# A change to a kernel

A Trainium2 kernel in Tile. Each change is traced through the code before it is run; then its result is given, and at the end why.

## The inputs

From the reference program:

~~~python
D_MODEL = 1024
BATCH = 1
SEQ = 512
DEPTH = 2
MEM_LEN = 256
GRID_W = 64
CHUNK = 128
Q_BLOCK = 128
EPS = 1e-6
GM_GROUPS = 4
GM_GROUP_DIM = 128
GM_WIDTH = GM_GROUPS * GM_GROUP_DIM
HEAD_DIM = 64
N_Q_HEADS = 8
N_KV_HEADS = 2
Q_PER_KV = N_Q_HEADS // N_KV_HEADS
ATT_WIDTH = N_Q_HEADS * HEAD_DIM
KV_WIDTH = N_KV_HEADS * HEAD_DIM
ROPE_THETA = 10000.0
MIX_WIDTH = GM_WIDTH + ATT_WIDTH
IN_WIDTH = 2 * GM_WIDTH + ATT_WIDTH + 2 * KV_WIDTH
SPLITS = (GM_WIDTH, 2 * GM_WIDTH, 2 * GM_WIDTH + ATT_WIDTH, 2 * GM_WIDTH + ATT_WIDTH + KV_WIDTH)
X_HEADS = 4
X_HEAD_DIM = D_MODEL // X_HEADS
N_EXPERTS = 16
EC_FACTOR = 2
EXPERT_FF = 1024
kernel_name = 'hybrid_gmlp_gqa_ec_encoder'
_drawn_inputs = setup_inputs
def setup_inputs(seed: int = 0) -> dict:
    key = jax.random.key(seed)
    ks = jax.random.split(key, 24)
    def nrm(k, shape, scale):
        return jax.random.normal(k, shape, jnp.float32) * scale
    def gain(k, shape):
        return 1.0 + 0.05 * jax.random.normal(k, shape, jnp.float32)
    L, D = DEPTH, D_MODEL
    return {
        'x': nrm(ks[0], (BATCH, SEQ, D), 1.0),
        'mem': nrm(ks[1], (BATCH, MEM_LEN, D), 1.0),
        'mix_norm_g': gain(ks[2], (L, D)),
        'w_in': nrm(ks[3], (L, D, IN_WIDTH), D ** -0.5),
        'gm_v_norm_g': gain(ks[4], (L, GM_WIDTH)),
        'gm_w_s': nrm(ks[5], (L, GM_GROUPS, CHUNK, CHUNK), CHUNK ** -0.5),
        'gm_b_s': gain(ks[6], (L, GM_GROUPS, CHUNK)),
        'q_norm_g': gain(ks[7], (L, HEAD_DIM)),
        'k_norm_g': gain(ks[8], (L, HEAD_DIM)),
        'branch_norm_g': gain(ks[9], (L, 2, GM_WIDTH)),
        'w_out': nrm(ks[10], (L, MIX_WIDTH, D), MIX_WIDTH ** -0.5),
        'xattn_norm_g': gain(ks[11], (L, D)),
        'mem_norm_g': gain(ks[12], (D,)),
        'xattn_w_q': nrm(ks[13], (L, D, D), D ** -0.5),
        'xattn_w_kv': nrm(ks[14], (L, D, 2 * D), D ** -0.5),
        'xattn_w_o': nrm(ks[15], (L, D, D), D ** -0.5),
        'ffn_norm_g': gain(ks[16], (L, D)),
        'w_router': nrm(ks[17], (L, D, N_EXPERTS), D ** -0.5),
        'w_gate': nrm(ks[18], (L, N_EXPERTS, D, EXPERT_FF), D ** -0.5),
        'w_up': nrm(ks[19], (L, N_EXPERTS, D, EXPERT_FF), D ** -0.5),
        'w_down': nrm(ks[20], (L, N_EXPERTS, EXPERT_FF, D), EXPERT_FF ** -0.5),
        'final_norm_g': gain(ks[21], (D,)),
    }
def setup_inputs(seed=0):
    import zlib
    import numpy as np
    out = dict(_drawn_inputs(seed))
    spreads = {}
    factors = {'xattn_norm_g': 5.971, 'mem_norm_g': 5.861, 'ffn_norm_g': 2.703}
    for name, (base, spread) in spreads.items():
        noise = np.random.default_rng([zlib.crc32(name.encode()), seed]).standard_normal(out[name].shape)
        drawn = base * np.exp(spread * noise) if base else spread * noise
        out[name] = jnp.asarray(drawn.astype(out[name].dtype))
    for name, factor in factors.items():
        out[name] = (out[name] * factor).astype(out[name].dtype)
    return out
~~~

## The kernel

This version passes the check below.

~~~python
import math
from contextlib import ExitStack
import numpy as np
import concourse.bass as bass
import concourse.mybir as mybir
F32 = mybir.dt.float32
F32R = mybir.dt.float32r
U32 = mybir.dt.uint32
I32 = mybir.dt.int32
BF16 = mybir.dt.bfloat16
AF = mybir.ActivationFunctionType
ALU = mybir.AluOpType
AX = mybir.AxisListType
PSUM = bass.MemoryType.PSUM
P = 128
D = 1024
S = 512
L = 2
M = 256
TT = S // P
KD = D // P
NE = 16
CAP = 64
FF = 1024
NH = 8
EPS = 1e-6
def build(tc, a, out):
    nc = tc.nc
    es = ExitStack()
    ent = es.enter_context
    def pool(stack, name, bufs=1, **kw):
        return stack.enter_context(tc.tile_pool(name=name, bufs=bufs, reuse_waits="tile", **kw))
    base = pool(es, "base")
    wk = pool(es, "wk", 2)
    RD, RM = 3, (11, 15)
    ring = [None]
    ps = ent(tc.tile_pool(name="ps", bufs=4, space=PSUM))
    def bank(tag):
        return ps.tile([P, 512], F32, name=tag, tag=tag, bufs=4)
    def slot(shape, dt, nm):
        return ring[0].tile(shape, dt, name=nm, tag="w")
    def load(src, b, c):
        t = slot([P, b, c], F32, "w")
        nc.sync.dma_start(t, src)
        return t
    def split_ps(p, hi, lo, col=None):
        if col is None:
            nc.scalar.activation(hi, p, AF.Copy)
            nc.vector.tensor_tensor(lo, p, hi.bitcast(F32), op=ALU.subtract)
        else:
            nc.scalar.activation(hi, p, AF.Copy, scale=col)
            nc.vector.scalar_tensor_tensor(lo, p, col, hi.bitcast(F32), op0=ALU.mult, op1=ALU.subtract)
    def mm3(o, lh, ll, rh, rl, start, stop):
        nc.tensor.matmul(o, lh, rh, start=start, stop=False)
        nc.tensor.matmul(o, lh, rl, start=False, stop=False)
        nc.tensor.matmul(o, ll, rh, start=False, stop=stop)
    def sumsq(dst, src, n):
        j = wk.tile([P, 1024], BF16, name="junk", tag="junk", bufs=1)
        nc.scalar.activation(j[:, 0:n], src, AF.Square, accum_out=dst)
    def rstd_from(dst, ssq, n):
        sh = list(ssq.shape)
        w = 1
        for d in sh[1:]:
            w *= d
        v = wk.tile(sh, F32, name="nv", tag=f"nv{w}")
        t = wk.tile(sh, F32, name="nt", tag=f"nt{w}")
        vec = nc.vector
        vec.tensor_scalar(v, ssq, 1.0 / n, EPS, op0=ALU.mult, op1=ALU.add)
        y = dst.bitcast(I32)
        vec.tensor_scalar(y, v.bitcast(I32), 1, None, op0=ALU.arith_shift_right)
        vec.tensor_scalar(y, y, -1, 0x5F3759DF, op0=ALU.mult, op1=ALU.add)
        vec.tensor_scalar(v, v, -0.5, None, op0=ALU.mult)
        for _ in range(3):
            vec.tensor_tensor(t, dst, dst, op=ALU.mult)
            vec.tensor_tensor(t, t, v, op=ALU.mult)
            vec.scalar_tensor_tensor(dst, t, 1.5, dst, op0=ALU.add, op1=ALU.mult)
    def x_stats():
        return (wk.tile([P, TT], F32, name="ssq_x", tag="ssq_x"), wk.tile([P, TT], F32, name="r_x", tag="r_x"))
    def tsl(t):
        return slice(t * P, (t + 1) * P)
    def nosync(after, before, why):
        tc.add_manual_dep(after.ins, before.ins.name,
                          mybir.DependencyInfo(mybir.DependencyClass.NoSync, mybir.DependencyReason.DATA), reason=why)
    x = base.tile([P, TT, D], F32, name="x")
    xin = a["x"].rearrange("(t p) d -> p t d", p=P)
    for t in range(TT):
        nc.sync.dma_start(x[:, t], xin[:, t])
    ident = base.tile([P, P], F32, name="ident")
    nc.scalar.dma_start(ident, a["cst"][:, 0:P])
    cols = base.tile([P, 80], F32, name="cols")
    nc.scalar.dma_start(cols, a["cols"])
    wrt = base.tile([P, L, KD, NE], F32, name="wrt")
    nc.scalar.dma_start(wrt, a["wrt"])
    ones = base.tile([P, 1], F32, name="ones")
    nc.vector.memset(ones, 1.0)
    C_MIX, C_XAT, C_FFN, C_BR, C_MEM, C_BS = 0, 16, 32, 48, 64, 72
    def col(base_, l, k):
        return cols[:, base_ + l * 8 + k:base_ + l * 8 + k + 1]
    nc.gpsimd.tensor_tensor(wrt, wrt, cols[:, C_FFN:C_FFN + 16].rearrange("p (l k) -> p l k", l=L)[:, :, :, None]
                            .broadcast_to([P, L, KD, NE]), op=ALU.mult)
    def x_transposed(hs, t):
        for half in range(2):
            p = bank("m")
            for kk in range(4):
                k = half * 4 + kk
                nc.tensor.transpose(p[:, tsl(kk)], x[:, t, tsl(k)], ident)
            p3 = p.rearrange("p (k s) -> p k s", k=4)
            split_ps(p3, hs[half][0][:, :, tsl(t)], hs[half][1][:, :, tsl(t)])
    def aT_tiles(aTp):
        return [(aTp.tile([P, 4, S], F32R, name="ah", tag="aT"), aTp.tile([P, 4, S], F32R, name="al", tag="aT"))
                for _ in range(2)]
    def stream(wp, src, c0, width, gain=None):
        kp = 2048 // width
        n = 512 // width
        v = src.rearrange("(k p) c -> p k c", p=P)
        nk = v.shape[1]
        for k0 in range(0, nk, kp):
            wt = load(v[:, k0:k0 + kp, c0:c0 + width], kp, width)
            yield from split_w(wp, wt, k0, gain)
    def split_sb(src, hi, lo, eng):
        nc.scalar.activation(hi, src, AF.Copy)
        eng.tensor_tensor(lo, src, hi.bitcast(F32), op=ALU.subtract)
    def split_w(wp, wt, k0, gain=None, eng=None):
        kp, width = wt.shape[1], wt.shape[2]
        n = 512 // width
        for s0 in range(0, kp, n):
            hi = wp.tile([P, n, width], F32R, name="wh", tag="wh")
            lo = wp.tile([P, n, width], F32R, name="wl", tag="wl")
            for i in range(n):
                if eng is not None:
                    split_sb(wt[:, s0 + i], hi[:, i], lo[:, i], eng)
                else:
                    split_ps(wt[:, s0 + i], hi[:, i], lo[:, i],
                             None if gain is None else col(gain[0], gain[1], k0 + s0 + i))
            yield [(k0 + s0 + i, hi[:, i], lo[:, i]) for i in range(n)]
    def tok_group(wp, tag, aT, src, c0, width, evac, gain=None, post=None):
        banks = [bank(tag) for _ in range(TT)]
        nk = src.shape[0] // P
        def mm(part, t):
            for k, wh, wl in part:
                h, lo = aT[k // 4]
                mm3(banks[t][:, 0:width], h[:, k % 4, tsl(t)], lo[:, k % 4, tsl(t)], wh, wl, k == 0, k == nk - 1)
        held = []
        for part in stream(wp, src, c0, width, gain):
            if post is not None and part[-1][0] >= nk - 2 * len(part):
                held += part
                if part[-1][0] < nk - 1:
                    continue
                part = held
                for t in range(TT + 1):
                    if t < TT:
                        mm(part, t)
                        evac(t, banks[t][:, 0:width])
                    if t > 0:
                        post(t - 1)
                return
            for one in part:
                for t in range(TT):
                    mm([one], t)
        for t in range(TT):
            evac(t, banks[t][:, 0:width])
    kvs = ExitStack()
    KV = None
    mem_src = a["mem"].rearrange("(t p) d -> p t d", p=P)
    def kv_tiles():
        return KV.tile([P, KD, M], F32, name="KT"), KV.tile([P, 2, D], F32, name="V")
    rm = base.tile([P, 2], F32, name="rm")
    def mem_transposed(mem, mTh, mTl, tmp=None):
        if tmp is None:
            ssm = wk.tile([P, 2], F32, name="ssm")
            for t in range(2):
                sumsq(ssm[:, t:t + 1], mem[:, t], D)
            rstd_from(rm, ssm, D)
        for t in range(2):
            nc.gpsimd.tensor_scalar(mem[:, t], mem[:, t], rm[:, t:t + 1], None, op0=ALU.mult)
        for k2 in range(KD // 2):
            p = bank("m")
            for i in range(2):
                for t in range(2):
                    nc.tensor.transpose(p[:, tsl(i * 2 + t)], mem[:, t, tsl(2 * k2 + i)], ident)
            for i in range(2):
                k = 2 * k2 + i
                ps_ = p[:, i * M:(i + 1) * M]
                if tmp is None:
                    split_ps(ps_, mTh[:, k], mTl[:, k], col(C_MEM, 0, k))
                else:
                    raw = tmp.tile([P, M], F32, name="mraw")
                    nc.scalar.activation(raw, ps_, AF.Copy, scale=col(C_MEM, 0, k))
                    split_sb(raw, mTh[:, k], mTl[:, k], nc.gpsimd)
    def kv_stream(wp, l, q):
        return stream(wp, a["xattn_w_kv"][l], q * 512, 512)
    def k_group(wp, n, mTs, KT, parts):
        ac = [bank("acc") for _ in range(4)]
        for part in parts:
            for k, wh, wl in part:
                for c in range(4):
                    mm3(ac[c][:, 0:M], wh[:, tsl(c)], wl[:, tsl(c)], mTs[0][:, k], mTs[1][:, k], k == 0, k == KD - 1)
        for c in range(4):
            nc.scalar.copy(KT[:, n * 4 + c], ac[c][:, 0:M])
    def v_group(wp, n, mTs, V, parts):
        ac = [bank("acc") for _ in range(2)]
        for part in parts:
            for k, wh, wl in part:
                for c in range(2):
                    mm3(ac[c], mTs[0][:, k, tsl(c)], mTs[1][:, k, tsl(c)], wh, wl, k == 0, k == KD - 1)
        for c in range(2):
            nc.scalar.copy(V[:, c, n * 512:(n + 1) * 512], ac[c])
    for l in range(L):
        dense = ExitStack()
        wp = pool(dense, f"wp{l}", 3)
        aTp = pool(dense, f"aT{l}", 4)
        s2 = ExitStack()
        if l == 0:
            KV = pool(kvs, "kv", side="right")
        ring[0] = pool(s2, f"ringd{l}", RD, side="right")
        atp = pool(s2, f"atp{l}", 2)
        s1 = ExitStack()
        at = pool(s1, f"at{l}")
        hT = aT_tiles(aTp)
        ssq, rx = x_stats()
        for t in range(TT):
            sumsq(ssq[:, t:t + 1], x[:, t], D)
            x_transposed(hT, t)
        rstd_from(rx, ssq, D)
        rows = at.tile([P, 768], F32, name="rows")
        nc.sync.dma_start(rows, a["rows"][:, l])
        wsT = at.tile([P, 4, P], F32, name="wsT")
        nc.sync.dma_start(wsT, a["wsT"][:, l * 4:(l + 1) * 4])
        rp = at.tile([P, 2, 2, TT, 64], F32, name="rp")
        for i in range(2):
            nc.sync.dma_start(rp[:, i], a["rope"])
        for i in range(2):
            for j in range(2):
                o0 = 512 + (2 * i + j) * 64
                nc.gpsimd.tensor_tensor(rp[:, i, j], rp[:, i, j],
                                        rows[:, None, o0:o0 + 64].broadcast_to([P, TT, 64]), op=ALU.mult)
        w_in = a["w_in"][l]
        gmix = (C_MIX, l)
        qd = at.tile([P, TT, 8, 2, 64], F32, name="qd", tag="qd")
        kd = at.tile([P, TT, 2, 2, 64], F32, name="kd")
        vv = at.tile([P, TT, P], F32, name="vv")
        sq = wk.tile([P, TT, 10], F32, name="sq")
        def qk_in(src, dst, nh, ssq, r):
            s3 = src.rearrange("p (h d) -> p h d", h=nh)
            j = at.tile([P, 8, 64], F32, name="rj", tag="rj", bufs=2)[:, 0:nh]
            nc.scalar.activation(j, s3, AF.Square, scale=r)
            nc.vector.tensor_scalar(dst[:, :, 0], s3, r, None, op0=ALU.mult)
            nc.vector.tensor_reduce(ssq, j, axis=AX.X, op=ALU.add)
        def rope(dst, nh, i, t):
            t1 = at.tile([P, 8, 64], F32, name="rt", tag="rj", bufs=2)[:, 0:nh]
            s = dst[:, :, 0]
            s4 = s.rearrange("p h (i two) -> p h i two", two=2)
            t4 = t1.rearrange("p h (i two) -> p h i two", two=2)
            st4 = rp[:, i, 1, t].rearrange("p (i two) -> p i two", two=2)
            for o in range(2):
                nc.gpsimd.tensor_tensor(t4[:, :, :, o], s4[:, :, :, 1 - o],
                                        st4[:, None, :, o].broadcast_to([P, nh, 32]), op=ALU.mult)
            nc.vector.tensor_tensor(s, s, rp[:, i, 0, t][:, None, :].broadcast_to([P, nh, 64]), op=ALU.mult)
            nc.gpsimd.tensor_tensor(dst[:, :, 1], s, t1, op=ALU.add)
            nc.vector.tensor_tensor(s, s, t1, op=ALU.add)
        def kv_evac(t, b):
            qk_in(b[:, 0:P], kd[:, t], 2, sq[:, t, 8:10], rx[:, t:t + 1])
            nc.scalar.activation(vv[:, t], b[:, P:M], AF.Copy, scale=rx[:, t:t + 1])
        tok_group(wp, "m", hT, w_in, 1536, 256, kv_evac, gmix)
        rk = wk.tile([P, TT, 2], F32, name="rk")
        rstd_from(rk, sq[:, :, 8:10], 64)
        for t in range(TT):
            nc.vector.tensor_tensor(kd[:, t, :, 0], kd[:, t, :, 0],
                                    rk[:, t][:, :, None].broadcast_to([P, 2, 64]), op=ALU.mult)
            rope(kd[:, t], 2, 1, t)
        ks = []
        for h in range(2):
            p = bank("m")
            for t in range(TT):
                nc.tensor.transpose(p[:, tsl(t)], kd[:, t, h].rearrange("p two d -> p (two d)"), ident)
            kh = at.tile([P, S], F32R, name="kh", bufs=2)
            kl = at.tile([P, S], F32R, name="kl", bufs=2)
            split_ps(p, kh, kl)
            ks.append((kh, kl))
        tok_group(wp, "acc", hT, w_in, 1024, 512,
                  lambda t, b: qk_in(b, qd[:, t], 8, sq[:, t, 0:8], rx[:, t:t + 1]), gmix,
                  post=lambda t: rope(qd[:, t], 8, 0, t))
        qsc = wk.tile([P, TT, 8], F32, name="qsc")
        rstd_from(qsc, sq[:, :, 0:8], 64)
        nqsc = wk.tile([P, TT, 8], F32, name="nqsc")
        nc.vector.tensor_scalar(nqsc, qsc, -0.125, None, op0=ALU.mult)
        nc.vector.tensor_scalar(qsc, qsc, 0.125, None, op0=ALU.mult)
        ath = atp.tile([P, 4, S], F32R, name="ath", tag="a2")
        atl = atp.tile([P, 4, S], F32R, name="atl", tag="a2")
        sqs = at.tile([P, S], F32, name="sqs")
        last_exp = [None]
        def q_stack(h):
            p = bank("m")
            for t in range(TT):
                nc.tensor.transpose(p[:, tsl(t)], qd[:, t, h].rearrange("p two d -> p (two d)"), ident)
            qs = at.tile([P, S], F32R, name="qs", bufs=2)
            nc.scalar.activation(qs, p, AF.Copy)
            nc.vector.tensor_tensor(qs[64:128], p[64:128], qs[64:128].bitcast(F32), op=ALU.subtract)
            return qs
        def probs(h, qs, t):
            kh, kl = ks[h // 4]
            s = bank("m")
            nc.tensor.matmul(s, qs[:, tsl(t)], kh, start=True, stop=False)
            nc.tensor.matmul(s, qs[:, tsl(t)], kl, start=False, stop=True)
            m = wk.tile([P, 1], F32, name="m", bufs=4)
            nc.vector.tensor_reduce(m, s, axis=AX.X, op=ALU.max)
            nb = wk.tile([P, 1], F32, name="nb", bufs=4)
            nc.vector.tensor_tensor(nb, m, nqsc[:, t, h:h + 1], op=ALU.mult)
            pt = at.tile([P, S], F32, name="P", bufs=7)
            rs = wk.tile([P, 1], F32, name="rs", bufs=4)
            last_exp[0] = nc.scalar.activation(pt, s, AF.Exp, bias=nb, scale=qsc[:, t, h:h + 1], accum_out=rs)
            ri = wk.tile([P, 1], F32, name="ri", bufs=4)
            nc.vector.reciprocal(ri, rs)
            nc.vector.tensor_scalar(pt, pt, ri, None, op0=ALU.mult)
            return pt
        def p_transposed(Ps, kt):
            p = bank("m")
            for t in range(TT):
                nc.tensor.transpose(p[:, tsl(t)], Ps[t][:, tsl(kt)], ident)
            o = at.tile([P, S], F32, name="PT", bufs=5)
            nc.scalar.copy(o, p)
            return o
        def pv_pair(hp, PTs):
            pv = bank("m")
            kvh = hp // 2
            for kt in range(TT):
                for i in range(2):
                    nc.tensor.matmul(pv[i * 64:(i + 1) * 64], vv[:, kt, kvh * 64:(kvh + 1) * 64], PTs[i][kt],
                                     start=kt == 0, stop=kt == TT - 1)
            if hp == 0:
                nc.scalar.activation(sqs, pv, AF.Square)
            else:
                sqt = at.tile([P, S], F32, name="sqt")
                nc.scalar.activation(sqt, pv, AF.Square)
                nc.gpsimd.tensor_tensor(sqs, sqs, sqt, op=ALU.add)
            split_ps(pv, ath[:, hp], atl[:, hp], col(C_BR, l, 4 + hp))
        prev, PTs = None, []
        for h in range(NH + 1):
            cur, PT = [], []
            qs = q_stack(h) if h < NH else None
            for t in range(TT):
                if h < NH:
                    cur.append(probs(h, qs, t))
                if h > 0:
                    PT.append(p_transposed(prev, t))
            if h > 0:
                PTs.append(PT)
                if h % 2 == 0:
                    pv_pair(h // 2 - 1, PTs[-2:])
            prev = cur
        last_exp = last_exp[0]
        v = at.tile([P, TT, S], F32, name="v")
        u = at.tile([P, TT, S], F32, name="u", tag="qd")
        ssv = wk.tile([P, TT], F32, name="ssv")
        tok_group(wp, "acc", hT, w_in, 512, 512,
                  lambda t, b: nc.vector.tensor_scalar(v[:, t], b, rx[:, t:t + 1], None, op0=ALU.mult), gmix)
        def gelu(dst, src, **kw):
            g = nc.scalar.activation(dst, src, AF.Gelu_apprx_tanh, **kw)
            nosync(g, last_exp, "one table switch")
        for t in range(TT):
            gelu(v[:, t], v[:, t])
            sumsq(ssv[:, t:t + 1], v[:, t], 512)
        tok_group(wp, "acc", hT, w_in, 0, 512, lambda t, b: gelu(u[:, t], b, scale=rx[:, t:t + 1]), gmix)
        rv = wk.tile([P, TT], F32, name="rv")
        rstd_from(rv, ssv, 512)
        for t in range(TT):
            nc.vector.scalar_tensor_tensor(v[:, t], v[:, t], rv[:, t:t + 1], rows[:, 0:512],
                                           op0=ALU.mult, op1=ALU.mult)
        r_at = wk.tile([P, TT], F32, name="r_at")
        pss = bank("m")
        for t in range(TT):
            nc.tensor.matmul(pss[:, t:t + 1], sqs[:, tsl(t)], ones, start=True, stop=True)
        rstd_from(r_at, pss[:, 0:TT], 512)
        def out_proj(tag, pair, r0, n, r, post=None):
            def evac(t, b):
                xs_ = x[:, t, n * 512:(n + 1) * 512]
                nc.vector.scalar_tensor_tensor(xs_, b, r[:, t:t + 1], xs_, op0=ALU.mult, op1=ALU.add)
            tok_group(wp, tag, [pair], a["w_out"][l][r0:r0 + 512], n * 512, 512, evac, post=post)
        ssg = wk.tile([P, TT], F32, name="ssg")
        r_gm = wk.tile([P, TT], F32, name="r_gm")
        gmh = aTp.tile([P, 4, S], F32R, name="gmh", tag="aT")
        gml = aTp.tile([P, 4, S], F32R, name="gml", tag="aT")
        for g in range(4):
            mx = bank("m")
            gs = tsl(g)
            nc.tensor.matmul(mx, wsT[:, g], v[:, :, gs], start=True, stop=True)
            nc.vector.scalar_tensor_tensor(u[:, :, gs], mx.rearrange("p (t c) -> p t c", t=TT),
                                           cols[:, C_BS + l * 4 + g:C_BS + l * 4 + g + 1], u[:, :, gs],
                                           op0=ALU.add, op1=ALU.mult)
        for g in range(4):
            p = bank("m")
            for t in range(TT):
                nc.tensor.transpose(p[:, tsl(t)], u[:, t, tsl(g)], ident)
            split_ps(p, gmh[:, g], gml[:, g], col(C_BR, l, g))
        for t in range(TT):
            sumsq(ssg[:, t:t + 1], u[:, t], 512)
        rstd_from(r_gm, ssg, 512)
        s1.close()
        out_proj("acc", (ath, atl), 512, 0, r_at)
        out_proj("acc", (ath, atl), 512, 1, r_at)
        if l == 0:
            mTs = [atp.tile([P, KD, M], F32R, name="mT", tag="a2") for _ in range(2)]
            mem_transposed(load(mem_src, 2, D), *mTs)
            KT, V = kv_tiles()
        out_proj("acc", (gmh, gml), 0, 0, r_gm)
        s3 = ExitStack()
        xb = pool(s3, f"xb{l}")
        hT = [(aTp.tile([P, 4, S], F32R, name="ah", tag="aT"), aTp.tile([P, 4, S], F32R, name="al", tag="aT")),
              (xb.tile([P, 4, S], F32R, name="ah1"), xb.tile([P, 4, S], F32R, name="al1"))]
        ssq, rx = x_stats()
        def x1_done(t):
            x_transposed(hT, t)
            sumsq(ssq[:, t:t + 1], x[:, t], D)
        out_proj("acc", (gmh, gml), 0, 1, r_gm, post=x1_done)
        rstd_from(rx, ssq, D)
        xsc = wk.tile([P, TT], F32, name="xsc")
        nc.vector.tensor_scalar(xsc, rx, 1.0 / 16.0, None, op0=ALU.mult)
        nxsc = wk.tile([P, TT], F32, name="nxsc")
        nc.vector.tensor_scalar(nxsc, rx, -1.0 / 16.0, None, op0=ALU.mult)
        if l == 0:
            for n in range(2):
                k_group(wp, n, mTs, KT, kv_stream(wp, 0, n))
        qh = xb.tile([P, KD, S], F32R, name="qh")
        ql = xb.tile([P, KD, S], F32R, name="ql")
        def q_group(n):
            ac = [bank("acc") for _ in range(4)]
            for part in stream(wp, a["xattn_w_q"][l], n * 512, 512, (C_XAT, l)):
                for k, wh, wl in part:
                    h, lo = hT[k // 4]
                    for c in range(4):
                        mm3(ac[c], wh[:, tsl(c)], wl[:, tsl(c)], h[:, k % 4], lo[:, k % 4], k == 0, k == KD - 1)
            for c in range(4):
                split_ps(ac[c], qh[:, n * 4 + c], ql[:, n * 4 + c])
        def scores(hp):
            Ps = []
            kk = []
            for i in range(2):
                h = 2 * hp + i
                hi = xb.tile([P, 2, M], F32R, name="kh", bufs=2)
                lo = xb.tile([P, 2, M], F32R, name="kl", bufs=2)
                split_ps(KT[:, 2 * h:2 * h + 2], hi, lo)
                kk.append((hi, lo))
            for t in range(TT):
                s = bank("m")
                for i in range(2):
                    h = 2 * hp + i
                    for c in range(2):
                        mm3(s[:, i * M:(i + 1) * M], qh[:, 2 * h + c, tsl(t)], ql[:, 2 * h + c, tsl(t)],
                            kk[i][0][:, c], kk[i][1][:, c], c == 0, c == 1)
                m = wk.tile([P, 2], F32, name="m2", bufs=4)
                nc.vector.tensor_reduce(m, s.rearrange("p (i m) -> p i m", i=2), axis=AX.X, op=ALU.max)
                nb = wk.tile([P, 2], F32, name="nb2", bufs=4)
                nc.vector.tensor_scalar(nb, m, nxsc[:, t:t + 1], None, op0=ALU.mult)
                pt = xb.tile([P, 2, M], F32, name="P", bufs=8)
                rs = wk.tile([P, 2], F32, name="rs2", bufs=4)
                for i in range(2):
                    nc.scalar.activation(pt[:, i], s[:, i * M:(i + 1) * M], AF.Exp, bias=nb[:, i:i + 1],
                                         scale=xsc[:, t:t + 1], accum_out=rs[:, i:i + 1])
                ri = wk.tile([P, 2], F32, name="ri2", bufs=4)
                nc.vector.reciprocal(ri, rs)
                for i in range(2):
                    nc.vector.tensor_scalar(pt[:, i], pt[:, i], ri[:, i:i + 1], None, op0=ALU.mult)
                Ps.append(pt)
            return Ps
        q_group(0)
        P0 = scores(0)
        q_group(1)
        P1 = scores(1)
        if l == 0:
            for n in range(2):
                v_group(wp, n, mTs, V, kv_stream(wp, 0, 2 + n))
        oT = []
        for hp, Ps in ((0, P0), (1, P1)):
            oh = aTp.tile([P, 4, S], F32R, name="oh", tag="aT")
            ol = aTp.tile([P, 4, S], F32R, name="ol", tag="aT")
            for i in range(2):
                h = 2 * hp + i
                Vh = xb.tile([P, 2, M], F32R, name="Vh", bufs=1)
                Vl = xb.tile([P, 2, M], F32R, name="Vl", bufs=1)
                split_ps(V[:, :, h * M:(h + 1) * M], Vh, Vl)
                PT = []
                for mt in range(2):
                    p = bank("m")
                    for t in range(TT):
                        nc.tensor.transpose(p[:, tsl(t)], Ps[t][:, i, tsl(mt)], ident)
                    ph = xb.tile([P, S], F32R, name="PTh", bufs=2)
                    pl = xb.tile([P, S], F32R, name="PTl", bufs=2)
                    split_ps(p, ph, pl)
                    PT.append((ph, pl))
                for c in range(2):
                    o = bank("acc")
                    for mt in range(2):
                        mm3(o, Vh[:, mt, tsl(c)], Vl[:, mt, tsl(c)], PT[mt][0], PT[mt][1], mt == 0, mt == 1)
                    split_ps(o, oh[:, 2 * i + c], ol[:, 2 * i + c])
            oT.append((oh, ol))
        s3.close()
        s2.close()
        if l == L - 1:
            kvs.close()
        rst = ExitStack()
        ring[0] = pool(rst, f"ringm{l}", RM[l], side="right")
        def o_evac(n):
            def f(t, b):
                xs_ = x[:, t, n * 512:(n + 1) * 512]
                nc.vector.tensor_tensor(xs_, b, xs_, op=ALU.add)
            return f
        tok_group(wp, "acc", oT, a["xattn_w_o"][l], 0, 512, o_evac(0))
        ssq, rx = x_stats()
        plg = bank("m")
        xt2 = pool(dense, f"x2t{l}")
        pos = (0, 2, 1, 3)
        def x2_done(t):
            x2t = xt2.tile([P, KD, P], F32, name="x2t")
            for half in range(2):
                p = bank("m")
                for kk in range(4):
                    nc.tensor.transpose(p[:, tsl(kk)], x[:, t, tsl(half * 4 + kk)], ident)
                cp = nc.scalar.copy if half == 0 else nc.vector.tensor_copy
                cp(x2t[:, half * 4:half * 4 + 4], p.rearrange("p (k s) -> p k s", k=4))
            j = pos[t]
            sumsq(ssq[:, j:j + 1], x[:, t], D)
            for k in range(KD):
                nc.tensor.matmul(plg[:, j * NE:(j + 1) * NE], x2t[:, k], wrt[:, l, k], start=k == 0, stop=k == KD - 1)
        tok_group(wp, "acc", oT, a["xattn_w_o"][l], 512, 512, o_evac(1), post=x2_done)
        dense.close()
        mo = ExitStack()
        kv_next = l + 1 < L
        if kv_next:
            wp2 = pool(mo, "wp_kv", 3)
            mem = load(mem_src, 2, D)
            mTs = [slot([P, KD, M], F32R, "mT") for _ in range(2)]
            wkv = a["xattn_w_kv"][l + 1].rearrange("(k p) c -> p k c", p=P)
            kvw = [[(k0, load(wkv[:, k0:k0 + 4, n * 512:(n + 1) * 512], 4, 512)) for k0 in (0, 4)] for n in range(3)]
        mp = pool(mo, f"mo{l}")
        iota = mp.tile([P, 513], F32, name="iota")
        nc.scalar.dma_start(iota, a["cst"][:, P:P + 513])
        gx = mp.tile([P, 8], F32, name="gx")
        ix = mp.tile([P, 8], F32, name="ix")
        rstd_from(rx, ssq, D)
        lg = mp.tile([P, TT, NE], F32, name="lg")
        sm = wk.tile([P, TT], F32, name="sm")
        def bc(v):
            return v[:, :, None].broadcast_to([P, TT, NE])
        nc.vector.tensor_tensor(lg, plg[:, 0:TT * NE].rearrange("p (t e) -> p t e", t=TT), bc(rx), op=ALU.mult)
        nc.vector.tensor_reduce(sm, lg, axis=AX.X, op=ALU.max)
        nc.vector.tensor_tensor(lg, lg, bc(sm), op=ALU.subtract)
        nc.scalar.activation(lg, lg, AF.Exp)
        nc.vector.tensor_reduce(sm, lg, axis=AX.X, op=ALU.add)
        nc.vector.reciprocal(sm, sm)
        nc.vector.tensor_tensor(lg, lg, bc(sm), op=ALU.mult)
        H = S // 2
        affT = mp.tile([2 * NE, H], F32, name="affT")
        pT = bank("m")
        for b in range(2):
            nc.tensor.transpose(pT[0:2 * NE, tsl(b)], lg[:, 2 * b:2 * b + 2].rearrange("p a e -> p (a e)"), ident)
        nc.vector.tensor_copy(affT, pT[0:2 * NE, 0:H])
        vals = mp.tile([2 * NE, CAP], F32, name="vals")
        idx = mp.tile([2 * NE, CAP], U32, name="idx")
        for r in range(CAP // 8):
            rs_ = slice(r * 8, (r + 1) * 8)
            nc.vector.max(vals[:, rs_], affT)
            nc.vector.max_index(idx[:, rs_], vals[:, rs_], affT)
            if r + 1 < CAP // 8:
                nc.vector.match_replace(affT, vals[:, rs_], affT, -1.0)
        vi = mp.tile([2 * NE, 2, 2, 2, CAP], F32, name="vi")
        for e in range(2):
            for rev in range(2):
                st = -1 if rev else 1
                nc.vector.tensor_copy(vi[:, 0, rev, e], vals[:, ::st])
                nc.vector.tensor_scalar(vi[:, 1, rev, e], idx[:, ::st], iota[0:2 * NE, 512:513], None, op0=ALU.add)
        pt = bank("m")
        for i in range(2):
            for rev in range(2):
                o0 = (2 * i + rev) * 2 * NE
                nc.tensor.transpose(pt[:, o0:o0 + 2 * NE], vi[:, i, rev].rearrange("p two s -> p (two s)"),
                                    ident[0:2 * NE, 0:2 * NE])
        ms = mp.tile([P, 4, 2, 8, 2], F32, name="ms")
        nc.vector.tensor_copy(ms, pt[:, 0:P].rearrange("p (f a j e) -> p f a j e", f=4, a=2, j=8))
        mk = mp.tile([P, 8, 2], F32, name="mk")
        va, vb, ia, ib = ms[:, 0, 0], ms[:, 1, 1], ms[:, 2, 0], ms[:, 3, 1]
        nc.vector.tensor_tensor(mk, va, vb, op=ALU.is_ge)
        nc.vector.tensor_tensor(ia, ia, ib, op=ALU.subtract)
        nc.vector.tensor_tensor(ia, ia, mk, op=ALU.mult)
        for e in range(2):
            sl = slice(e * 64, (e + 1) * 64)
            nc.vector.tensor_tensor(ix[sl], ia[sl, :, e], ib[sl, :, e], op=ALU.add)
        for e in range(2):
            sl = slice(e * 64, (e + 1) * 64)
            nc.vector.tensor_tensor(gx[sl], va[sl, :, e], vb[sl, :, e], op=ALU.max)
        wg_, wu_, wd_ = a["w_gate"][l], a["w_up"][l], a["w_down"][l]
        def wload(src, e, k0):
            return load(src[e].rearrange("(k p) c -> p k c", p=P)[:, k0:k0 + 2], 2, D)
        def one_hot(pr):
            o = mp.tile([P, S], F32R, name="oS", bufs=2)
            nc.vector.tensor_scalar(o, iota[:, 0:512], ix[:, pr:pr + 1], None, op0=ALU.is_equal)
            return o
        rsl = mp.tile([P, 8], F32, name="rsl")
        def gather(prs, src):
            n = len(prs)
            oG = mp.tile([P, TT, n, P], F32R, name="oG", tag="oG")
            xT = mp.tile([P, KD, n, P], F32, name="xT", tag="xT")
            p1 = bank("m")
            for i, pr in enumerate(prs):
                o = one_hot(pr)
                p = bank("m")
                for t in range(TT):
                    nc.tensor.transpose(p[:, tsl(t)], o[:, tsl(t)].bitcast(F32), ident)
                nc.scalar.copy(oG[:, :, i], p.rearrange("p (t s) -> p t s", t=TT))
            for i, pr in enumerate(prs):
                for t in range(TT):
                    j = pos[t]
                    nc.tensor.matmul(p1[:, i:i + 1], oG[:, t, i].bitcast(F32), rx[:, j:j + 1], start=t == 0, stop=t == TT - 1)
            nc.vector.tensor_copy(rsl[:, prs[0]:prs[0] + n], p1[:, 0:n])
            def step(k):
                xkh = mp.tile([P, TT, P], F32R, name="xkh", bufs=2)
                xkl = mp.tile([P, TT, P], F32R, name="xkl", bufs=2)
                nc.scalar.activation(xkh, src[:, :, tsl(k)], AF.Copy)
                (nc.vector if pr == 0 else nc.gpsimd).tensor_tensor(xkl, src[:, :, tsl(k)], xkh.bitcast(F32), op=ALU.subtract)
                p = bank("m")
                w = n * P
                for t in range(TT):
                    for i, hsrc in enumerate((xkh, xkl)):
                        nc.tensor.matmul(p[:, 0:w], hsrc[:, t], oG[:, t].rearrange("p i s -> p (i s)"),
                                         start=(t == 0 and i == 0), stop=(t == TT - 1 and i == 1))
                nc.scalar.activation(xT[:, k], p[:, 0:w].rearrange("p (i s) -> p i s", i=n), AF.Copy, scale=col(C_FFN, l, k))
            return xT, step
        def kv_split(ws):
            for k0, wt in ws:
                yield from split_w(wp2, wt, k0, eng=nc.gpsimd)
        if kv_next:
            mem_transposed(mem, *mTs, tmp=wp2)
            KT, V = kv_tiles()
            for n in range(2):
                k_group(wp2, n, mTs, KT, kv_split(kvw[n]))
            v_group(wp2, 0, mTs, V, kv_split(kvw[2]))
        xs = mp.tile([P, TT, D], F32, name="xs")
        for t in range(TT):
            nc.scalar.copy(xs[:, t], x[:, t])
        groups = [[0], [1, 2], [3, 4], [5, 6], [7]]
        where = {pr: (g, i) for g, prs in enumerate(groups) for i, pr in enumerate(prs)}
        xT, step = gather(groups[0], x)
        step(0)
        for pr in range(NE // 2):
            ee = (2 * pr, 2 * pr + 1)
            g, i2 = where[pr]
            rs1 = rsl[:, pr:pr + 1]
            accs = [[bank("acc") for _ in range(2)] for _ in range(2)]
            for k0 in range(0, KD, 2):
                ws = {}
                for e in range(2):
                    for gi, src in enumerate((wg_, wu_)):
                        ws[gi, e] = wload(src, ee[e], k0)
                for kk in range(2):
                    k = k0 + kk
                    if pr == 0 and k + 1 < KD:
                        step(k + 1)
                    for gi in range(2):
                        for n in range(2):
                            for e in range(2):
                                nc.tensor.matmul(accs[gi][n][e * 64:(e + 1) * 64], xT[:, k, i2, e * 64:(e + 1) * 64],
                                                 ws[gi, e][:, kk, n * 512:(n + 1) * 512], start=k == 0, stop=k == KD - 1)
            if pr == groups[g][-1] and g + 1 < len(groups):
                xT, step = gather(groups[g + 1], xs)
                for k in range(KD):
                    step(k)
            hs = mp.tile([P, 2, 512], F32, name="hs")
            hTt = mp.tile([P, 8, P], F32, name="hTt")
            for n in range(2):
                nc.scalar.activation(hs[:, n], accs[0][n], AF.Silu, scale=rs1)
                nc.vector.scalar_tensor_tensor(hs[:, n], accs[1][n], rs1, hs[:, n], op0=ALU.mult, op1=ALU.mult)
                p = bank("m")
                for j in range(4):
                    nc.tensor.transpose(p[:, tsl(j)], hs[:, n, tsl(j)], ident)
                nc.vector.tensor_copy(hTt[:, n * 4:(n + 1) * 4], p.rearrange("p (j s) -> p j s", j=4))
            if pr == 0 and kv_next:
                v_group(wp2, 1, mTs, V, kv_split([(k0, load(wkv[:, k0:k0 + 4, 3 * 512:2048], 4, 512)) for k0 in (0, 4)]))
            ys = [bank("acc") for _ in range(2)]
            for k0 in range(0, KD, 2):
                wd = [wload(wd_, ee[e], k0) for e in range(2)]
                for kk in range(2):
                    k = k0 + kk
                    for n in range(2):
                        for e in range(2):
                            nc.tensor.matmul(ys[n][e * 64:(e + 1) * 64], hTt[:, k, e * 64:(e + 1) * 64],
                                             wd[e][:, kk, n * 512:(n + 1) * 512], start=k == 0, stop=k == KD - 1)
            yy = []
            oS = one_hot(pr)
            for n in range(2):
                yh = mp.tile([P, 512], F32R, name="yh", bufs=2)
                yl = mp.tile([P, 512], F32R, name="yl", bufs=2)
                split_ps(ys[n], yh, yl, gx[:, pr:pr + 1])
                yy.append((yh, yl))
            for t in range(TT):
                for n in range(2):
                    o = bank("m")
                    nc.tensor.matmul(o, oS[:, tsl(t)], yy[n][0], start=True, stop=False)
                    nc.tensor.matmul(o, oS[:, tsl(t)], yy[n][1], start=False, stop=True)
                    xs_ = x[:, t, n * 512:(n + 1) * 512]
                    nc.vector.tensor_tensor(xs_, o, xs_, op=ALU.add)
        mo.close()
        rst.close()
    fin = ExitStack()
    fp = pool(fin, "fin", 2)
    fg = fp.tile([P, D], F32, name="fg", bufs=1)
    nc.scalar.dma_start(fg, a["fg"])
    ssq, rx = x_stats()
    for t in range(TT):
        sumsq(ssq[:, t:t + 1], x[:, t], D)
    rstd_from(rx, ssq, D)
    for t in range(TT):
        o = fp.tile([P, D], F32, name="o")
        nc.vector.scalar_tensor_tensor(o, x[:, t], rx[:, t:t + 1], fg, op0=ALU.mult, op1=ALU.mult)
        nc.sync.dma_start(out.rearrange("(t p) d -> p t d", p=P)[:, t], o)
    fin.close()
    es.close()
_BIG = ("w_in", "w_out", "xattn_w_q", "xattn_w_kv", "xattn_w_o", "w_gate", "w_up", "w_down")
def host_arrays(inp):
    f = np.float32
    g = {k: np.asarray(v) for k, v in inp.items()}
    arr = {k: np.ascontiguousarray(g[k]) for k in _BIG}
    arr["x"] = np.ascontiguousarray(g["x"].reshape(S, D))
    arr["mem"] = np.ascontiguousarray(g["mem"].reshape(M, D))
    def cols(v):
        return v.reshape(-1, P).T
    arr["cols"] = np.ascontiguousarray(np.concatenate(
        [cols(g["mix_norm_g"]), cols(g["xattn_norm_g"]), cols(g["ffn_norm_g"]), cols(g["branch_norm_g"]),
         cols(g["mem_norm_g"]), cols(g["gm_b_s"])], axis=1))
    qk = []
    for l in range(L):
        for v in (g["q_norm_g"][l], g["k_norm_g"][l]):
            qk += [v, v.reshape(32, 2)[:, ::-1].reshape(64)]
    row = np.stack([np.concatenate([g["gm_v_norm_g"][l]] + qk[4 * l:4 * l + 4]) for l in range(L)])
    arr["rows"] = np.ascontiguousarray(np.broadcast_to(row, (P,) + row.shape))
    arr["fg"] = np.ascontiguousarray(np.broadcast_to(g["final_norm_g"], (P, D)))
    arr["wsT"] = np.ascontiguousarray(g["gm_w_s"].transpose(3, 0, 1, 2).reshape(P, L * 4, P))
    arr["wrt"] = np.ascontiguousarray(g["w_router"].reshape(L, KD, P, NE).transpose(2, 0, 1, 3))
    t = np.arange(S)
    fr = np.exp((-math.log(10000.0) * np.arange(16, dtype=f) / f(16)).astype(f)).astype(f)
    ang = np.concatenate([(t // 64).astype(f)[:, None] * fr, (t % 64).astype(f)[:, None] * fr], axis=1)
    c, s = np.cos(ang).astype(f), np.sin(ang).astype(f)
    c2 = np.repeat(c, 2, axis=1)
    s2 = np.stack([-s, s], axis=-1).reshape(S, 64)
    rope = np.stack([c2, s2]).reshape(2, TT, P, 64).transpose(2, 0, 1, 3)
    arr["rope"] = np.ascontiguousarray(rope.astype(f))
    cst = np.zeros((P, 641), f)
    cst[:, 0:128] = np.eye(P, dtype=f)
    cst[:, 128:640] = np.arange(512, dtype=f)
    cst[NE:, 640] = S // 2
    arr["cst"] = cst
    return arr
def kernel(**inputs):
    import concourse.bacc as bacc
    import concourse.tile as tile
    from concourse.bass_utils import run_bass_kernel_spmd
    arr = host_arrays(inputs)
    nc = bacc.Bacc("TRN2", target_bir_lowering=False, num_devices=1)
    a = {k: nc.dram_tensor("i_" + k, v.shape, mybir.dt.from_np(v.dtype), kind="ExternalInput").ap()
         for k, v in arr.items()}
    out = nc.dram_tensor("o_x", (S, D), F32, kind="ExternalOutput").ap()
    with tile.TileContext(nc) as tc:
        build(tc, a, out)
    r = run_bass_kernel_spmd(nc, [{"i_" + k: v for k, v in arr.items()}], core_ids=[0])
    return r.results[0]["o_x"].reshape(1, S, D)
~~~

## The check

Each version is built for the chip and then run in the instruction-level simulator with its race detector on. The run must end, and the outputs must be finite and agree with the reference within bounds. A version can fail by a data race, a semaphore race, a deadlock, NaN or inf, wrong values, a read of memory that it has not written, or a refusal by the build. The simulator fills memory that was never written with NaN and refuses most reads of bytes that still belong to an earlier tile. Tile gives a tile its slot at its first write; tiles of one tag take their slots in the order in which the code first writes them, while other ready work may be reordered; a deadlock over slots is found when the kernel is built.

## Change 1, to the kernel above

~~~diff
--- before.py
+++ after.py
@@ -36,7 +36,11 @@
     ring = [None]
     ps = ent(tc.tile_pool(name="ps", bufs=4, space=PSUM))
     def bank(tag):
-        return ps.tile([P, 512], F32, name=tag, tag=tag, bufs=4)
+        return ps.tile([P, 512], F32, name=tag, tag=tag, bufs=4 if tag == "acc" else 2)
+    turn = [0]
+    def bank2():
+        turn[0] ^= 1
+        return bank("ms"[turn[0]])
     def slot(shape, dt, nm):
         return ring[0].tile(shape, dt, name=nm, tag="w")
     def load(src, b, c):
@@ -100,7 +104,7 @@
                             .broadcast_to([P, L, KD, NE]), op=ALU.mult)
     def x_transposed(hs, t):
         for half in range(2):
-            p = bank("m")
+            p = bank2()
             for kk in range(4):
                 k = half * 4 + kk
                 nc.tensor.transpose(p[:, tsl(kk)], x[:, t, tsl(k)], ident)
@@ -134,7 +138,7 @@
                              None if gain is None else col(gain[0], gain[1], k0 + s0 + i))
             yield [(k0 + s0 + i, hi[:, i], lo[:, i]) for i in range(n)]
     def tok_group(wp, tag, aT, src, c0, width, evac, gain=None, post=None):
-        banks = [bank(tag) for _ in range(TT)]
+        banks = [bank(tag) if tag else bank2() for _ in range(TT)]
         nk = src.shape[0] // P
         def mm(part, t):
             for k, wh, wl in part:
@@ -174,7 +178,7 @@
         for t in range(2):
             nc.gpsimd.tensor_scalar(mem[:, t], mem[:, t], rm[:, t:t + 1], None, op0=ALU.mult)
         for k2 in range(KD // 2):
-            p = bank("m")
+            p = bank2() if tmp is None else bank("acc")
             for i in range(2):
                 for t in range(2):
                     nc.tensor.transpose(p[:, tsl(i * 2 + t)], mem[:, t, tsl(2 * k2 + i)], ident)
@@ -261,7 +265,7 @@
         def kv_evac(t, b):
             qk_in(b[:, 0:P], kd[:, t], 2, sq[:, t, 8:10], rx[:, t:t + 1])
             nc.scalar.activation(vv[:, t], b[:, P:M], AF.Copy, scale=rx[:, t:t + 1])
-        tok_group(wp, "m", hT, w_in, 1536, 256, kv_evac, gmix)
+        tok_group(wp, None, hT, w_in, 1536, 256, kv_evac, gmix)
         rk = wk.tile([P, TT, 2], F32, name="rk")
         rstd_from(rk, sq[:, :, 8:10], 64)
         for t in range(TT):
@@ -299,7 +303,7 @@
             return qs
         def probs(h, qs, t):
             kh, kl = ks[h // 4]
-            s = bank("m")
+            s = bank("s")
             nc.tensor.matmul(s, qs[:, tsl(t)], kh, start=True, stop=False)
             nc.tensor.matmul(s, qs[:, tsl(t)], kl, start=False, stop=True)
             m = wk.tile([P, 1], F32, name="m", bufs=4)
@@ -334,20 +338,21 @@
                 nc.scalar.activation(sqt, pv, AF.Square)
                 nc.gpsimd.tensor_tensor(sqs, sqs, sqt, op=ALU.add)
             split_ps(pv, ath[:, hp], atl[:, hp], col(C_BR, l, 4 + hp))
-        prev, PTs = None, []
+        PTs, prev, qs = [], None, q_stack(0)
         for h in range(NH + 1):
-            cur, PT = [], []
-            qs = q_stack(h) if h < NH else None
+            cur, PT, nqs = [], [], None
             for t in range(TT):
                 if h < NH:
                     cur.append(probs(h, qs, t))
+                if t == 1 and h + 1 < NH:
+                    nqs = q_stack(h + 1)
                 if h > 0:
                     PT.append(p_transposed(prev, t))
             if h > 0:
                 PTs.append(PT)
                 if h % 2 == 0:
                     pv_pair(h // 2 - 1, PTs[-2:])
-            prev = cur
+            prev, qs = cur, nqs
         last_exp = last_exp[0]
         v = at.tile([P, TT, S], F32, name="v")
         u = at.tile([P, TT, S], F32, name="u", tag="qd")
@@ -381,14 +386,14 @@
         gmh = aTp.tile([P, 4, S], F32R, name="gmh", tag="aT")
         gml = aTp.tile([P, 4, S], F32R, name="gml", tag="aT")
         for g in range(4):
-            mx = bank("m")
+            mx = bank2()
             gs = tsl(g)
             nc.tensor.matmul(mx, wsT[:, g], v[:, :, gs], start=True, stop=True)
             nc.vector.scalar_tensor_tensor(u[:, :, gs], mx.rearrange("p (t c) -> p t c", t=TT),
                                            cols[:, C_BS + l * 4 + g:C_BS + l * 4 + g + 1], u[:, :, gs],
                                            op0=ALU.add, op1=ALU.mult)
         for g in range(4):
-            p = bank("m")
+            p = bank2()
             for t in range(TT):
                 nc.tensor.transpose(p[:, tsl(t)], u[:, t, tsl(g)], ident)
             split_ps(p, gmh[:, g], gml[:, g], col(C_BR, l, g))
@@ -432,8 +437,7 @@
             for c in range(4):
                 split_ps(ac[c], qh[:, n * 4 + c], ql[:, n * 4 + c])
         def scores(hp):
-            Ps = []
-            kk = []
+            Ps, kk = [], []
             for i in range(2):
                 h = 2 * hp + i
                 hi = xb.tile([P, 2, M], F32R, name="kh", bufs=2)
@@ -441,7 +445,7 @@
                 split_ps(KT[:, 2 * h:2 * h + 2], hi, lo)
                 kk.append((hi, lo))
             for t in range(TT):
-                s = bank("m")
+                s = bank("s")
                 for i in range(2):
                     h = 2 * hp + i
                     for c in range(2):
@@ -506,13 +510,13 @@
             return f
         tok_group(wp, "acc", oT, a["xattn_w_o"][l], 0, 512, o_evac(0))
         ssq, rx = x_stats()
-        plg = bank("m")
+        plg = bank("s")
         xt2 = pool(dense, f"x2t{l}")
         pos = (0, 2, 1, 3)
         def x2_done(t):
             x2t = xt2.tile([P, KD, P], F32, name="x2t")
             for half in range(2):
-                p = bank("m")
+                p = bank2()
                 for kk in range(4):
                     nc.tensor.transpose(p[:, tsl(kk)], x[:, t, tsl(half * 4 + kk)], ident)
                 cp = nc.scalar.copy if half == 0 else nc.vector.tensor_copy
@@ -599,10 +603,10 @@
             n = len(prs)
             oG = mp.tile([P, TT, n, P], F32R, name="oG", tag="oG")
             xT = mp.tile([P, KD, n, P], F32, name="xT", tag="xT")
-            p1 = bank("m")
+            p1 = bank2()
             for i, pr in enumerate(prs):
                 o = one_hot(pr)
-                p = bank("m")
+                p = bank2()
                 for t in range(TT):
                     nc.tensor.transpose(p[:, tsl(t)], o[:, tsl(t)].bitcast(F32), ident)
                 nc.scalar.copy(oG[:, :, i], p.rearrange("p (t s) -> p t s", t=TT))
@@ -616,7 +620,7 @@
                 xkl = mp.tile([P, TT, P], F32R, name="xkl", bufs=2)
                 nc.scalar.activation(xkh, src[:, :, tsl(k)], AF.Copy)
                 (nc.vector if pr == 0 else nc.gpsimd).tensor_tensor(xkl, src[:, :, tsl(k)], xkh.bitcast(F32), op=ALU.subtract)
-                p = bank("m")
+                p = bank2()
                 w = n * P
                 for t in range(TT):
                     for i, hsrc in enumerate((xkh, xkl)):
@@ -668,7 +672,7 @@
             for n in range(2):
                 nc.scalar.activation(hs[:, n], accs[0][n], AF.Silu, scale=rs1)
                 nc.vector.scalar_tensor_tensor(hs[:, n], accs[1][n], rs1, hs[:, n], op0=ALU.mult, op1=ALU.mult)
-                p = bank("m")
+                p = bank2()
                 for j in range(4):
                     nc.tensor.transpose(p[:, tsl(j)], hs[:, n, tsl(j)], ident)
                 nc.vector.tensor_copy(hTt[:, n * 4:(n + 1) * 4], p.rearrange("p (j s) -> p j s", j=4))
@@ -692,7 +696,7 @@
                 yy.append((yh, yl))
             for t in range(TT):
                 for n in range(2):
-                    o = bank("m")
+                    o = bank2()
                     nc.tensor.matmul(o, oS[:, tsl(t)], yy[n][0], start=True, stop=False)
                     nc.tensor.matmul(o, oS[:, tsl(t)], yy[n][1], start=False, stop=True)
                     xs_ = x[:, t, n * 512:(n + 1) * 512]
~~~

### Trace

1. The hunks in order.
   - `bank`: tag "acc" keeps 4 slots and every other tag gets 2. The new `bank2()` alternates tags "s" and "m".
   - `x_transposed`: `p` comes from `bank2()`.
   - `tok_group`: four banks from `bank2()` when `tag` is None, and the k/v projection (width 256) now passes None.
   - `mem_transposed`: `p` from `bank2()`, or from "acc" when `tmp` is given.
   - `probs`: score bank `s` moves to tag "s".
   - Head loop: `q_stack(0)` is hoisted, and `q_stack(h + 1)` is issued at `t == 1`.
   - Gating `mx` and `p`: `bank2()`.
   - `scores`: `Ps, kk` on one line, and `s` on tag "s".
   - `plg`: tag "s". `x2_done`: `p` from `bank2()`.
   - `gather` (`p1`, `p`), `step`, the `hs` transposes and the final scatter `o`: `bank2()`.
   - Left on "m": the k stacks, `q_stack`, `p_transposed`, `pv_pair`, `pss`, the probability transposes of the second attention, `pT` and `pt`.

2. PSUM space. Each `[P, 512]` F32 tile is 2048 bytes per partition, one bank. The total is acc 4 + m 2 + s 2 = 8 banks, and the Trainium skill's PSUM page gives 8 banks per partition. It fits exactly. The old layout was 4 + 4.

3. `tok_group` with None. From `turn = 0`, each `x_transposed` call makes two `bank2()` calls, so four calls make 8 and the parity returns to 0. The four banks are s, m, s, m: both slots of both tags. While they accumulate, `stream` and `split_w` take no PSUM, and `kv_evac` takes none. The earlier transposes are evacuated by `split_ps` without needing these banks. After evacuation the k stacks take "m". Does anything inside the group need a fifth bank? No line does.

4. `plg` on "s". It is held from its first matmul in `x2_done(0)` until the `lg` multiply. That leaves one "s" slot for the `p` tiles of `x2_done(1..3)`, and each of those is drained by a copy into `x2t`. Slots come from whatever is free, so the single remaining slot recycles: progress is serial but possible. `x2t` has one buffer, freed by the `plg` matmuls, which need no new bank. This closes.

5. `gather`. For `n = 2`, `p1` takes one parity, and the two `p` tiles take the other and then the same one. `p1` is first written after both `p` tiles' transposes, and `rsl`'s copy releases it before the steps need more than the free slots. A `p` needs only `oG` to be evacuated, and `oG` is released by steps of the earlier group that come before it. This closes too.

6. The `q_stack` hoist. `qs` has 2 buffers. At head h, `qs(h)` is read by `probs(h, 2)` and `probs(h, 3)`, while `qs(h+1)` takes the slot of `qs(h-1)`, whose readers all lie in the previous trip. At h = 7 `nqs` stays None, and at h = 8 `qs` is not used. Data is sound.

7. The head loop's slots. Unchanged lines: `pt = at.tile([P, S], F32, name="P", bufs=7)` and `o = at.tile([P, S], F32, name="PT", bufs=5)`. `PTs[-2:]` hands `pv_pair` two heads, eight PT tiles, against 5 slots. How does the passing kernel get through this? The `pv` matmuls run kt-major over `i in range(2)`, so PT[0][0] and PT[1][0] are freed after the kt = 0 pair, provided `pv` already has a bank.

8. Trip h = 1 with the new tags. `p_transposed(head 0, 0..3)` fills PT slots 1 to 4. Each `p` bank drains by `nc.scalar.copy(o, p)`, as a PT slot is free every time. No `pv_pair` runs, since `h % 2` is 1.

9. Trip h = 2. The "m" tiles in code order are: pT0 (head 1, kt 0), `q_stack(3)` at t = 1, pT1, pT2, pT3, then `pv`.
   - pT0: its copy takes PT slot 5. All five PT slots are now held by head 0's four and head 1's kt 0.
   - `q_stack(3)`: drained into `qs`, whose slot is free (step 6). Its "m" bank returns.
   - pT1: transposed into "m" bank A. Its copy needs a sixth PT slot and waits.
   - pT2: transposed into "m" bank B. Its copy waits likewise.
   - pT3: needs an "m" bank. A and B are both held.
   - `pv`: needs an "m" bank and is first written after pT3 in its tag.

10. What could free a PT slot? The only readers of head 0's PT tiles and of head 1's kt 0 tile are the lines `nc.tensor.matmul(pv[i * 64:(i + 1) * 64], vv[...], PTs[i][kt], ...)`. They write `pv`, which has no bank. What could free A or B? Only the copies into PT slots 6 and 7. So the cycle is: `pv` waits for a bank, the banks wait for PT slots, and the PT slots wait for `pv`. Other ready work does not help, because `probs` uses "s" and never returns an "m" bank.

11. Could `pv` go earlier, right after pT0? Tiles of one tag are first written in the code's order, so pT1, pT2 and pT3 precede `pv` in "m". The q stacks and the next trip's tiles do not alter that.

12. The same count on the passing version. Four "m" banks: pT1, pT2 and pT3 hold three undrained, and `pv` takes the fourth. At t = 3, the score bank of `probs(2, 3)` shares the tag: pT1, pT2, that score bank and pT3 make 4. pT3's transposes release head 1's P tiles, the exponential gets its P slot, and the score bank goes to `pv`. Then kt = 0 frees two PT slots and the rest drains. So the old code needs exactly the four banks that "m" used to have. Moving the scores to "s" removed one claimant, but the slot cut from 4 to 2 leaves a demand of 4 against 2.

13. The remaining places, briefly. In the second attention, transposes on "m" drain into `ph`/`pl` with 2 buffers, read by matmuls into "acc" banks that need no "m". The "acc" tiles in `mem_transposed` with `tmp` drain into `mraw` and are not held together with later ones. The final scatter drains into `x`. None of these forms a cycle.

14. Weighing. No new operand is illegal: all the moved tiles are PSUM banks used by the same engines. No unwritten read was found. The slot cycle at h = 2 of layer 0 does not depend on timing: three undrained transposes plus `pv` are demanded of a two-slot tag, in fixed order. The forecast is a deadlock over slots, met when the kernel is built.

Verdict before the run: it deadlocks (chance of passing: 4 in 100).

### Result

The version deadlocked.

~~~text
DeadlockException: Deadlock detected!
Tile m_840 (needed by I-841, InstMatmult from kernel.py::323) is waiting for a slot of tag 'm' (without tag= or offset=, a tile's tag is its name) of pool 'ps' (bufs=2); all of that tag's slots are held by m_800, m_820.
Tile PT_805 (needed by I-806, InstTensorCopy from kernel.py::325) is waiting for a slot of tag 'PT' (without tag= or offset=, a tile's tag is its name) of pool 'at0' (bufs=5); all of that tag's slots are held by PT_689, PT_717, PT_737, PT_757, PT_777.
Tile s_879 (needed by I-880, InstMatmult from kernel.py::307) is waiting for a slot of tag 's' (without tag= or offset=, a tile's tag is its name) of pool 'ps' (bufs=2); all of that tag's slots are held by s_827, s_859.
Tile P_834 (needed by I-836, InstActivation from kernel.py::315) is waiting for a slot of tag 'P' (without tag= or offset=, a tile's tag is its name) of pool 'at0' (bufs=7); all of that tag's slots are held by P_678, P_698, P_726, P_746, P_766, P_786, P_814.
Tile w_1981 (needed by I-1982, InstDMACopy from kernel.py::48) is waiting for a slot of tag 'w' (without tag= or offset=, a tile's tag is its name) of pool 'ringd0' (bufs=3); all of that tag's slots are held by w_1769, w_1843, w_1915.
Tile wh_1819 (needed by I-1821, InstActivation from kernel.py::52) is waiting for a slot of tag 'wh' (without tag= or offset=, a tile's tag is its name) of pool 'wp0' (bufs=3); all of that tag's slots are held by wh_1771, wh_1787, wh_1803.
If the tiles on a line above must be live at the same time, raise bufs= for their tag or give some of them another tag.
  line 764, in kernel: with tile.TileContext(nc) as tc:
~~~

## Trying a fix

Step 9 found this cycle: m_800, m_820 and the waiting m_840 are pT1, pT2 and pT3 of trip h = 2, and PT_805 is pT1's copy. `pv` must get a bank outside "m"; "s" serves, because the scores drain without it and SBUF need not grow.

~~~diff
--- before.py
+++ after.py
@@ -326,5 +326,5 @@
             return o
         def pv_pair(hp, PTs):
-            pv = bank("m")
+            pv = bank("s")
             kvh = hp // 2
             for kt in range(TT):
~~~

With `probs(2, 2)` drained, `pv` takes one "s" slot beside the bank of `probs(2, 3)`. Its kt = 0 matmuls free two PT slots, pT1 and pT2 drain, and pT3 gets a bank. PSUM stays at 8 banks. The new risk is that the next trip's scores queue behind `pv`; their only claims are already satisfiable. A later slot cycle hidden by this build stop is the larger risk, though the remaining two-slot uses recount as closed. Chance of passing: 87 in 100.

The patched version passed the check.

The run passed the check, on the simulator and not on a chip: it cures the fault for the check, with "m" and "s" still at two slots. "The scores drain without it" holds only up to `probs(2, 2)`; the exponential of `probs(2, 3)` waits for a P slot that pT3 frees. The patch gives up letting the next trip's scores pass `pv` in "s"; tag "acc" is another place, not run. Nor was a bank outside "m" the only cure: with eight PT slots every copy of the two heads would have a slot, if SBUF has the room; that was not run either.

## Why change 1 failed

The deciding rule comes from the check's description: tiles of one tag are first written in the code's order, and by the message a slot is not handed on while its tile still has readers to run. So the matmuls that would empty PT stood behind pT3, whose transposes wait for a bank that only a copy into PT can release. Before the change, the four "m" slots kept `pv` within reach.

On a chip. The build stops while the instructions are being ordered, so no program exists and nothing reaches a chip.

The trace in hindsight. Steps 9 and 10 decided it, and the message bears out their count. Step 12's recount holds: kt 1, kt 2, the score bank and kt 3 make four on the passing version, and kt 1, kt 2, kt 3 and `pv` make four against two here. The result settles step 11: `pv` did not get ahead. Steps 4, 5 and 13, on `plg`, `gather` and the other users of the tags, lie after the build's stop; the patched version keeps those lines and passes.

To carry over. When a tag loses slots, in PSUM or SBUF, count the tiles of that tag that wait undrained on another full tag, and add the later tile of the same tag whose use would free that other tag. If nothing else frees either tag, a sum above the slots left is a deadlock.
